# A change to a kernel

A Trainium2 kernel in Tile for eight cores. Each change is traced through the code before it is run; then its result is given, and at the end why.

## The inputs

From the reference program:

~~~python
D_MODEL = 1024
BATCH = 1
SEQ = 2048
DEPTH = 1
D_CONV = 512
CONV_K = 3
N_HEADS = 8
HEAD_DIM = 64
D_ATTN = N_HEADS * HEAD_DIM
N_IDX_HEADS = 8
IDX_DIM = 64
TOPK_MAX = 256
Q_BLOCK = 128
N_BUCKETS = 32
MAX_EXACT = 16
MAX_DISTANCE = 128
D_FF = -(-8 * D_MODEL // (3 * 256)) * 256
EPS = 1e-6
PROJ_SIZES = (
    D_CONV, D_CONV, D_CONV,
    D_ATTN, HEAD_DIM, HEAD_DIM,
    N_IDX_HEADS * IDX_DIM, IDX_DIM,
    N_IDX_HEADS,
    D_MODEL, D_MODEL,
)
N_PROJ = int(sum(PROJ_SIZES))
PROJ_SPLITS = [int(v) for v in np.cumsum(PROJ_SIZES)[:-1]]
kernel_name = "hybrid_shortconv_dsa_gated_block"
_drawn_inputs = setup_float32
def setup_float32(seed: int = 0) -> dict:
    key = jax.random.key(0)
    ks = jax.random.split(key, 16)
    f32 = jnp.float32
    nrm = lambda k, shape, scale: jax.random.normal(k, shape, f32) * scale
    return {
        "x": nrm(ks[0], (BATCH, SEQ, D_MODEL), 1.0),
        "g_mix": 1.0 + nrm(ks[1], (DEPTH, D_MODEL), 0.02),
        "w_in": nrm(ks[2], (DEPTH, D_MODEL, N_PROJ), D_MODEL ** -0.5),
        "b_gate": nrm(ks[3], (DEPTH, 2 * D_MODEL), 0.02),
        "conv_w": nrm(ks[4], (DEPTH, CONV_K, D_CONV), CONV_K ** -0.5),
        "w_branch_a": nrm(ks[5], (DEPTH, D_CONV, D_MODEL), D_CONV ** -0.5),
        "w_branch_b": nrm(ks[6], (DEPTH, D_ATTN, D_MODEL), D_ATTN ** -0.5),
        "w_out": nrm(ks[7], (DEPTH, D_MODEL, D_MODEL), D_MODEL ** -0.5),
        "rel_bias": nrm(ks[8], (N_BUCKETS, N_HEADS), 0.5),
        "g_ffn": 1.0 + nrm(ks[9], (DEPTH, D_MODEL), 0.02),
        "w_ffn_gate": nrm(ks[10], (DEPTH, D_MODEL, D_FF), D_MODEL ** -0.5),
        "w_ffn_up": nrm(ks[11], (DEPTH, D_MODEL, D_FF), D_MODEL ** -0.5),
        "w_ffn_down": nrm(ks[12], (DEPTH, D_FF, D_MODEL), D_FF ** -0.5),
        "g_final": 1.0 + nrm(ks[13], (D_MODEL,), 0.02),
    }
def setup_float32(seed=0):
    import zlib
    import numpy as np
    out = dict(_drawn_inputs(seed))
    spreads = {}
    factors = {'b_gate': 8.0, 'rel_bias': 3.096, 'g_ffn': 4.255, 'g_final': 2.743}
    for name, (base, spread) in spreads.items():
        noise = np.random.default_rng([zlib.crc32(name.encode()), seed]).standard_normal(out[name].shape)
        drawn = base * np.exp(spread * noise) if base else spread * noise
        out[name] = __import__('jax').numpy.asarray(drawn.astype(out[name].dtype))
    for name, factor in factors.items():
        out[name] = (out[name] * factor).astype(out[name].dtype)
    return out
def setup_inputs():
    return {k: jnp.asarray(v).astype(jnp.bfloat16) for k, v in setup_float32(0).items()}
~~~

## The kernel

This version passes the check below. Lines that stand in the diff are not repeated here, as marked.

~~~python
import math
import numpy as np
import ml_dtypes
import concourse.bass as bass
from concourse import mybir
BF = mybir.dt.bfloat16
F32 = mybir.dt.float32
F16 = mybir.dt.float16
ALU = mybir.AluOpType
AF = mybir.ActivationFunctionType
AX = mybir.AxisListType
S, D, H, DFF, TOPK = 2048, 1024, 8, 2816, 256
NFB = DFF // 128
EPS = 1e-6
BIG = 1e30
N_ITER = 10
GROUPS = [list(range(8))]
def input_shard_spec():
    return {}
def _bucket(n):
    n = np.maximum(n, 0)
    with np.errstate(divide="ignore"):
        large = 16 + (
            np.log(np.maximum(n, 1).astype(np.float32) / np.float32(16))
            / np.float32(math.log(8.0))
            * np.float32(16)
        ).astype(np.int32)
    return np.where(n < 16, n, np.minimum(large, 31))
def _tables():
    u = np.arange(-124, 260)
    oh = np.zeros((4, 32, u.size), np.float32)
    for i in range(4):
        bk = _bucket(i + 128 - u)
        oh[i] = bk[None, :] == np.arange(32)[:, None]
    oh = oh.reshape(128, u.size).astype(ml_dtypes.bfloat16)
    t = np.arange(S)
    n = (t + 1).astype(np.float64)
    big = n > TOPK
    k = np.where(big, TOPK, 1)
    tok = np.zeros((S, 8), np.float32)
    ncols = np.where(t < 1024, 1024.0, 2048.0)
    tok[:, 0] = ncols / n
    tok[:, 1] = np.sqrt((k - 1) / (n - k + 1)) * 1.001 + 1e-3
    tok[:, 2] = np.sqrt((n - k) / k) * 1.001 + 1e-3
    tok[:, 3] = np.where(big, 3e38, -1e20)
    tok[:, 4] = np.where(big, 1e-30, 1e6)
    tok[:, 5] = (t >= 2).astype(np.float32)
    pad = np.zeros((1, 15 * 128), np.float32)
    pad[:, : 7 * 128] = -BIG
    tri = np.where(np.arange(128)[None, :] > np.arange(128)[:, None], -BIG, 0.0)
    return oh, tok, pad.astype(ml_dtypes.bfloat16), tri.astype(ml_dtypes.bfloat16)
def kernel(tc, ins, outs):
    nc = tc.nc
    V, A, G, PE, SP = nc.vector, nc.scalar, nc.gpsimd, nc.tensor, nc.sync
    out = outs[0]
    x = ins["x"][0]
    w_in = ins["w_in"][0].rearrange("(c p) n -> p c n", p=128)
    wa_d = ins["w_branch_a"][0].rearrange("(c p) n -> p c n", p=128)
    wb_d = ins["w_branch_b"][0].rearrange("(c p) n -> p c n", p=128)
    wo_d = ins["w_out"][0].rearrange("(c p) n -> p c n", p=128)
    wg_d = ins["w_ffn_gate"][0].rearrange("(c p) n -> p c n", p=128)
    wu_d = ins["w_ffn_up"][0].rearrange("(c p) n -> p c n", p=128)
    wd_d = ins["w_ffn_down"][0].rearrange("(c p) n -> p c n", p=128)
    oh_np, tok_np, pad_np, tri_np = _tables()
    oh_d = nc.inline_tensor(oh_np, name="oh_tab")
    tok_d = nc.inline_tensor(tok_np, name="tok_tab")
    pad_d = nc.inline_tensor(pad_np, name="pad_tab")
    tri_d = nc.inline_tensor(tri_np, name="tri_tab")
    id_d = nc.inline_tensor(np.eye(128, dtype=np.float32).astype(ml_dtypes.bfloat16), name="id_tab")
    pid = nc.partition_id()
    from contextlib import ExitStack
    with ExitStack() as st:
        const = st.enter_context(tc.sbuf_pool(name="const", bufs=1))
        wp = st.enter_context(tc.sbuf_pool(name="wp", bufs=7))
        big = st.enter_context(tc.psum_pool(name="big", bufs=2))
        acc = st.enter_context(tc.psum_pool(name="acc", bufs=4))
        dram = st.enter_context(tc.tile_pool(name="dram", bufs=1, space=bass.MemoryType.DRAM))
        def cst(shape, dt, name):
            return const.tile(shape, dt, name=name)
        def pacc(shape=(128, 512), dt=F32):
# ... lines 81 to 144 stand in the diff
            rms(xs[s][:], gmix, hs[s][:], 128, f"m{s}")
            tp = pacc([128, 8, 128], BF)
            for c in range(8):
                PE.transpose(tp[:, c, :], hs[s][:, 128 * c : 128 * c + 128], ident[:])
            A.copy(hTv[:, :, s, 2:130], tp[:])
        rms(xh[:], gmix, hh[:], 4, "mh")
        tp = pacc([128, 8, 4], BF)
        for c in range(8):
            PE.transpose(tp[:, c, :], hh[:, 128 * c : 128 * c + 128], ident[0:4, 0:4])
        V.tensor_copy(hTv[:, :, :, 0:2], tp[:].rearrange("p c (s t) -> p c s t", s=2))
        def mm_cols(ps, wt, lo, n, halo=False):
            for c in range(8):
                PE.matmul(ps, wt[:, c, lo : lo + n], hT[:, c, :] if halo else hTv[:, c, :, 2:130], start=c == 0, stop=c == 7)
        mine = at([64, 3, 256], BF, "mine")
        every = at([64, 8, 3, 256], BF, "every", tag="T0")
        for i, lo in ((1, 640), (0, 0), (2, 64)):
            ps = pacc([64, 256])
            mm_cols(ps[:], w_kvi, lo, 64)
            (A.copy if i == 1 else V.tensor_copy)(mine[:, i, :], ps[:])
        cc_cm = tc.collective(replica_groups=GROUPS, shared_outs=[every[:]], sems=1)
        cc = cc_cm.__enter__()
        inc = cc.remote_dma_broadcast_einops(
            every[:].rearrange("p r i t -> p r (i t)"), mine[:].rearrange("p i t -> p (i t)"),
            remote_sem=cc.sems[0], repeat="R p f -> S p R f")
# ... lines 169 to 175 stand in the diff
            V.tensor_copy(iqT[:, b, :], ps[:])
        diag = at([128, 2, 8, 128], BF, "diag")
        iwt = at([128, 2, 8], F32, "iwt")
        for s in range(2):
            ps = pacc([128, 8])
            for c in range(8):
                PE.matmul(ps[:], hTv[:, c, s, 2:130], w_kvi[:, c, 704:712], start=c == 0, stop=c == 7)
# ... lines 183 to 188 stand in the diff
            A.mul(qT[:, b, :], ps[:], 0.125)
        rdiff = cst([128, 8], F32, "rdiff")
        rhi = cst([128, 8], BF, "rhi")
        rlo = cst([128, 8], BF, "rlo")
        V.tensor_tensor(rdiff[:], rel4[:], r31[:], ALU.subtract)
        V.tensor_copy(rhi[:], rdiff[:])
        V.tensor_tensor(rlo[:], rdiff[:], rhi[:], ALU.subtract)
        bd = cst([128, 2, 4, 8], BF, "bd")
        V.memset(bd[:], 0.0)
        for i in range(4):
            V.tensor_copy(bd[32 * i : 32 * i + 32, 0, i, :], rhi[32 * i : 32 * i + 32, :])
            V.tensor_copy(bd[32 * i : 32 * i + 32, 1, i, :], rlo[32 * i : 32 * i + 32, :])
        biasT = at([128, 2, 2, 2, 4, 128], BF, "biasT")
        for j in range(2):
            for q in range(4):
                ps = pacc([128, 8, 2, 4, 8])
                for g in range(8):
                    tg = 8 * q + g
                    o = 124 + 128 * (1 - j) - 4 * tg
                    PE.matmul(ps[:, g], ohs[:, o : o + 128], bd[:].rearrange("p a i h -> p (a i h)"), start=g == 0, stop=g == 7, skip_group_check=True)
                for hl in range(2):
                    for par in range(2):
                        o_ap = biasT[:, hl, j, par, :, 32 * q : 32 * q + 32].rearrange("p h (g i) -> p g i h", i=4)
                        V.tensor_copy(o_ap, ps[:, :, hl, :, par::2])
        pT = cst([128, 28], F32, "pT")
# ... lines 214 to 386 stand in the diff
            o = [pacc([128, 4, 65]) for _ in range(2)]
            for c in range(nch):
                near = nch - 1 - c
                L = pbig()
                for par in range(2):
                    Lp = L[:, 512 * par : 512 * par + 512]
# ... lines 393 to 399 stand in the diff
                A.activation(p[:].rearrange("p h t -> p (h t)"), L[:], AF.Exp)
                V.tensor_tensor(pm[:], p[:], selT[s][:, c, None, :].broadcast_to([128, 8, 128]), ALU.mult)
                for par in range(2):
# ... lines 403 to 409 stand in the diff
            ps = pacc([128, 4, 128], BF)
# ... lines 411 to 442 stand in the diff
            wg = wload(wg_d[:, :, 512 * q : 512 * q + n], 8, n)
            wu = wload(wu_d[:, :, 512 * q : 512 * q + n], 8, n)
            for b in range(0, n // 128, 2):
                pg, pu = pacc([128, 2, 256]), pacc([128, 2, 256])
                for w, p in ((wg, pg), (wu, pu)):
                    for e in range(2):
                        for c in range(8):
                            PE.matmul(p[:, e, :], w[:, c, 128 * (b + e) : 128 * (b + e) + 128], h2T[:, c].rearrange("p s t -> p (s t)"), start=c == 0, stop=c == 7)
                f = 4 * q + b
                sg = ffp.tile([128, 2, 256], F32, name="sg", tag="sg", bufs=2)
# ... lines 453 to 459 stand in the diff
                for f in range(NFB):
                    PE.matmul(ps[:, 512 * n : 512 * n + 512], ff[:, f, 128 * s : 128 * s + 128], wds[f // 4][:, f % 4, 512 * n : 512 * n + 512], start=f == 0, stop=f == NFB - 1)
            x2 = ffp.tile([128, D], F32, name=f"x2{s}")
            o = ffp.tile([128, D], BF, name=f"o{s}")
# ... lines 464 to 469 stand in the diff
~~~

## The check

Each version is built for the chip and then run in the instruction-level simulator with its race detector on. The run must end, and the outputs must be finite and agree with the reference within bounds. A version can fail by a data race, a semaphore race, a deadlock, NaN or inf, wrong values, a read of memory that it has not written, or a refusal by the build. The simulator fills memory that was never written with NaN and refuses most reads of bytes that still belong to an earlier tile. Tile gives a tile its slot at its first write; tiles of one tag take their slots in the order in which the code first writes them, while other ready work may be reordered; a deadlock over slots is found when the kernel is built.

## Change 1, to the kernel above

~~~diff
--- before.py
+++ after.py
@@ -81,64 +81,68 @@
             return acc.tile(list(shape), dt, name="acc", tag="acc")
         def pbig():
             return big.tile([128, 1024], F32, name="big", tag="big")
-        xs = [cst([128, D], BF, f"x{s}") for s in range(2)]
-        xh = cst([4, D], BF, "xh")
-        ident = cst([128, 128], BF, "ident")
-        gmix = cst([128, D], BF, "gmix")
-        gffn = cst([128, D], BF, "gffn")
-        gfin = cst([128, D], BF, "gfin")
-        tok = [cst([128, 8], F32, f"tok{s}") for s in range(2)]
-        for s in range(2):
-            SP.dma_start(out=xs[s][:], in_=x[bass.ds(pid * 128 + 1024 * s, 128), :])
-        A.dma_start(out=xh[0:2, :], in_=x[bass.ds((pid * 128 + 2046) % 2048, 2), :])
-        A.dma_start(out=xh[2:4, :], in_=x[bass.ds(pid * 128 + 1022, 2), :])
-        A.dma_start(out=gmix[:], in_=ins["g_mix"][0].partition_broadcast(128))
-        A.dma_start(out=ident[:], in_=id_d[:, :])
-        for s in range(2):
-            A.dma_start(out=tok[s][:], in_=tok_d[bass.ds(pid * 128 + 1024 * s, 128), :])
+        att_cm = tc.sbuf_pool(name="att", bufs=1)
+        att = att_cm.__enter__()
+        def at(shape, dt, name, **kw):
+            return att.tile(shape, dt, name=name, **kw)
         def wload(src, c, n):
             t = wp.tile([128, c, n], BF, name="w", tag="w")
             SP.dma_start(out=t[:], in_=src)
             return t
-        att_cm = tc.sbuf_pool(name="att", bufs=1)
-        att = att_cm.__enter__()
-        def at(shape, dt, name, **kw):
-            return att.tile(shape, dt, name=name, **kw)
+        xs = [cst([128, D], BF, f"x{s}") for s in range(2)]
+        xh = at([4, D], BF, "xh", tag="T7")
+        ident = cst([128, 128], BF, "ident")
+        gmix = const.tile([128, D], BF, name="gmix", tag="gmix")
+        gffn = cst([128, D], BF, "gffn")
+        tok = [cst([128, 8], F32, f"tok{s}") for s in range(2)]
+        padrow = at([1, 1024], BF, "padrow", tag="T5")
+        ones1 = cst([1, 128], BF, "ones1")
+        tri = cst([128, 128], BF, "tri")
+        ohs = at([128, oh_np.shape[1]], BF, "ohs")
+        rel4 = cst([128, 8], BF, "rel4")
+        r31 = cst([128, 8], BF, "r31")
+        prow = cst([28, 128], BF, "prow")
+        mhalf = cst([128, 1], F32, "mhalf")
+        phalf = cst([128, 1], F32, "phalf")
+        iota8 = cst([128, 8], F32, "iota8")
+        hflag = cst([128, 1], F32, "hflag")
         w_kvi = at([128, 8, 712], BF, "w_kvi", tag="T6")
+        V.memset(mhalf[:], -0.5)
+        V.memset(phalf[:], 0.5)
+        V.memset(ones1[:], 1.0)
+        for s in range(2):
+            SP.dma_start(out=xs[s][:], in_=x[bass.ds(pid * 128 + 1024 * s, 128), :])
+        A.dma_start(out=gmix[:], in_=ins["g_mix"][0].partition_broadcast(128))
+        A.dma_start(out=ident[:], in_=id_d[:, :])
         SP.dma_start(out=w_kvi[:], in_=w_in[:, :, 2048:2760])
         w_q = wload(w_in[:, :, 1536:2048], 8, 512)
-        padrow = cst([1, 1024], BF, "padrow")
-        ones1 = cst([1, 128], BF, "ones1")
-        tri = cst([128, 128], BF, "tri")
+        w_cc = wload(w_in[:, :, 512:1024], 8, 512)
+        w_cx = wload(w_in[:, :, 1024:1536], 8, 512)
+        w_cb = wload(w_in[:, :, 0:512], 8, 512)
+        G.dma_start(out=xh[0:2, :], in_=x[bass.ds((pid * 128 + 2046) % 2048, 2), :])
+        G.dma_start(out=xh[2:4, :], in_=x[bass.ds(pid * 128 + 1022, 2), :])
+        for s in (1, 0):
+            G.dma_start(out=tok[s][:], in_=tok_d[bass.ds(pid * 128 + 1024 * s, 128), :])
         G.dma_start(out=padrow[:], in_=pad_d[:, bass.ds(pid * 128, 1024)])
         G.dma_start(out=tri[:], in_=tri_d[:, :])
-        V.memset(ones1[:], 1.0)
-        ohs = at([128, oh_np.shape[1]], BF, "ohs")
         G.dma_start(out=ohs[:], in_=oh_d[:, :])
-        rel4 = cst([128, 8], BF, "rel4")
         for i in range(4):
             G.dma_start(out=rel4[32 * i : 32 * i + 32, :], in_=ins["rel_bias"][:, :])
-        r31 = cst([128, 8], BF, "r31")
         G.dma_start(out=r31[:], in_=ins["rel_bias"][31, :].partition_broadcast(128))
-        prow = cst([28, 128], BF, "prow")
         G.dma_start(out=prow[0:12, :], in_=ins["conv_w"][0].rearrange("k (c p) -> (k c) p", p=128))
         G.dma_start(out=prow[12:28, :], in_=ins["b_gate"][0].rearrange("(c p) -> c p", p=128))
+        G.dma_start(out=hflag[:], in_=tok_d[bass.ds(pid * 128, 1), 5].partition_broadcast(128))
         G.dma_start(out=gffn[:], in_=ins["g_ffn"][0].partition_broadcast(128))
-        G.dma_start(out=gfin[:], in_=ins["g_final"][:].partition_broadcast(128))
-        mhalf = cst([128, 1], F32, "mhalf")
-        V.memset(mhalf[:], -0.5)
-        iota8 = cst([128, 8], F32, "iota8")
         G.iota(iota8[:], pattern=[[1, 8]], base=0, channel_multiplier=0, allow_small_or_imprecise_dtypes=True)
-        junk = cst([128, D], BF, "junk")
         def rms(src, gb, dst, p, tag):
             ss = cst([128, 1], F32, f"ss{tag}")
             rs = cst([128, 1], F32, f"rs{tag}")
-            A.activation(junk[:p, :], src, AF.Square, accum_out=ss[:p, :])
+            A.activation(dst, src, AF.Square, accum_out=ss[:p, :])
             V.tensor_scalar(ss[:p, :], ss[:p, :], 1.0 / D, EPS, ALU.mult, ALU.add)
             G.tensor_tensor(rs[:p, :], ss[:p, :], mhalf[:p, :], ALU.pow)
             V.scalar_tensor_tensor(dst, src, rs[:p, :], gb[:p, :], ALU.mult, ALU.mult)
         hs = [cst([128, D], BF, f"h{s}") for s in range(2)]
-        hh = cst([4, D], BF, "hh")
+        hh = at([4, D], BF, "hh", tag="T8")
         hT = cst([128, 8, 260], BF, "hT")
         hTv = hT[:].rearrange("p c (s t) -> p c s t", s=2)
         for s in range(2):
@@ -169,7 +173,6 @@
         cc.wait_inc(cc.sems[0], 16, acquire=[every[:]])
         cc_cm.__exit__(None, None, None)
         iqT = at([128, 4, 256], BF, "iqT")
-        qT = at([128, 4, 256], BF, "qT")
         for b in range(4):
             ps = pacc([128, 256])
             mm_cols(ps[:], w_kvi, 128 + 128 * b, 128)
@@ -183,6 +186,152 @@
             V.tensor_copy(iwt[:, s, :], ps[:])
             for h in range(8):
                 V.tensor_scalar(diag[:, s, h, :], ident[:], iwt[:, s, h : h + 1], None, ALU.mult)
+        NB = 23
+        vpid = nc.vector.partition_id()
+        ev = every[:].rearrange("p r i (s t) -> p i s r t", s=2)
+        wins = {}
+        def window(i):
+            li = at([128, NB * 128], BF, f"lin{i}", tag=f"TL{i}")
+            w = at([128, 2048], BF, f"win{i}")
+            G.memset(li[:, 0 : 7 * 128], 0.0)
+            for half in range(2):
+                for s in range(2):
+                    o = li[64 * half : 64 * half + 64, (7 + 8 * s) * 128 : (15 + 8 * s) * 128].rearrange("p (r t) -> p r t", t=128)
+                    (A.copy if half == 1 and s == 1 else V.tensor_copy)(o, ev[:, i, s])
+            V.tensor_copy(w[:], li[:, bass.ds(vpid * 128, 2048)])
+            wins[i] = w
+        window(1)
+        def values():
+            window(0)
+            lv = at([64, NB * 128], BF, "lv", tag="T3")
+            wv = at([64, 2048], BF, "wv", tag="T4")
+            G.memset(lv[:, 0 : 7 * 128], 0.0)
+            for s in range(2):
+                o = lv[:, (7 + 8 * s) * 128 : (15 + 8 * s) * 128].rearrange("p (r t) -> p r t", t=128)
+                A.copy(o, ev[:, 2, s])
+            V.tensor_copy(wv[:], lv[:, bass.ds(vpid * 128, 2048)])
+            vw = at([128, 16, 65], BF, "vw")
+            V.memset(vw[:, :, 64:65], 1.0)
+            for q in range(2):
+                ps = pacc([128, 8, 64], BF)
+                for g in range(8):
+                    c = 8 * q + g
+                    PE.transpose(ps[:, g, :], wv[:, 128 * c : 128 * c + 128], ident[0:64, 0:64])
+                A.copy(vw[:, 8 * q : 8 * q + 8, 0:64], ps[:])
+            return vw
+        selT = [None, None]
+        def small(name, n=1):
+            return at([128, n], F32, name)
+        raws, stats = {}, {}
+        def scores(s):
+            W = 1024 * (s + 1)
+            ng = W // 512
+            raw = at([128, W], F32, f"raw{s}", tag=("T3", "T6")[s])
+            raws[s] = raw
+            st6 = at([128, ng, 6], F32, f"st6{s}")
+            mv = small(f"mv{s}", 2)
+            for g in range(ng):
+                sc = pacc()
+                rts = []
+                for hp in range(4):
+                    d = pbig()
+                    for par in range(2):
+                        PE.matmul(d[:, 512 * par : 512 * par + 512], iqT[64 * par : 64 * par + 64, hp, 128 * s : 128 * s + 128],
+                                  wins[1][64 * par : 64 * par + 64, 512 * g : 512 * g + 512], start=True, stop=True)
+                    r = att.tile([128, 2, 512], BF, name="r", tag="r", bufs=6)
+                    if hp % 2 == 0:
+                        A.activation(r[:].rearrange("p a b -> p (a b)"), d[:], AF.Relu)
+                    else:
+                        V.tensor_scalar(r[:].rearrange("p a b -> p (a b)"), d[:], 0.0, None, ALU.max)
+                    if g == ng - 1:
+                        G.affine_select(r[:, :, 384:512], r[:, :, 384:512], pattern=[[0, 2], [-1, 128]], compare_op=ALU.is_ge, fill=0.0, base=0, channel_multiplier=1)
+                    rts.append(r)
+                for hp in range(4):
+                    for par in range(2):
+                        PE.matmul(sc[:], diag[:, s, 2 * hp + par, :], rts[hp][:, par, :], start=hp == 0 and par == 0, stop=hp == 3 and par == 1, skip_group_check=True)
+                V.bn_stats(st6[:, g, :], sc[:])
+                if g < 2:
+                    PE.matmul(sc[:], ones1[:], padrow[:, 512 * g : 512 * g + 512], start=False, stop=True, skip_group_check=True)
+                if g == ng - 1:
+                    PE.matmul(sc[:, 384:512], ident[:], tri[:], start=False, stop=True, skip_group_check=True)
+                A.copy(raw[:, 512 * g : 512 * g + 512], sc[:])
+            V.bn_aggr(mv[:], st6[:].rearrange("p g s -> p (g s)"))
+            stats[s] = mv
+        def topk(s):
+            W = 1024 * (s + 1)
+            tk, mv, raw = tok[s], stats[s], raws[s]
+            mu, e2, sd, lo, hi, wd, sa, sb = (small(f"{n}{s}") for n in ("mu", "e2", "sd", "lo", "hi", "wd", "sa", "sb"))
+            V.tensor_scalar(mu[:], mv[:, 0:1], tk[:, 0:1], None, ALU.mult)
+            V.scalar_tensor_tensor(e2[:], mv[:, 0:1], mv[:, 0:1], mv[:, 1:2], ALU.mult, ALU.add)
+            V.tensor_scalar(e2[:], e2[:], tk[:, 0:1], None, ALU.mult)
+            V.tensor_tensor(sd[:], mu[:], mu[:], ALU.mult)
+            V.tensor_tensor(e2[:], e2[:], sd[:], ALU.subtract)
+            V.tensor_scalar(e2[:], e2[:], 0.0, None, ALU.max)
+            G.tensor_tensor(sd[:], e2[:], phalf[:], ALU.pow)
+            V.tensor_scalar(lo[:], sd[:], tk[:, 1:2], -1.0, ALU.mult, ALU.mult)
+            V.tensor_tensor(lo[:], lo[:], mu[:], ALU.add)
+            V.tensor_scalar(wd[:], tk[:, 1:2], tk[:, 2:3], None, ALU.add)
+            V.tensor_scalar(wd[:], wd[:], sd[:], tk[:, 4:5], ALU.mult, ALU.add)
+            V.reciprocal(sa[:], wd[:])
+            V.tensor_scalar(sb[:], lo[:], sa[:], -1.0, ALU.mult, ALU.mult)
+            y = small(f"y{s}")
+            cnts = small(f"cn{s}", N_ITER)
+            dd = small(f"dd{s}")
+            hi_ = small(f"hy{s}")
+            if s == 1:
+                s16 = at([128, W], F16, "s16", tag="TL1")
+                j16 = at([128, W], F16, "j16", tag="T0")
+                A.activation(s16[:], raw[:], AF.Relu, bias=sb[:], scale=sa[:])
+                s32 = raw
+                A.activation(s32[:], raw[:], AF.Relu, bias=sb[:], scale=sa[:])
+                V.memset(y[:], 0.5)
+                for i in range(N_ITER):
+                    V.tensor_scalar(j16[:], s16[:], y[:], 0.0, ALU.is_ge, ALU.add, accum_out=cnts[:, i : i + 1])
+                    V.tensor_scalar(dd[:], cnts[:, i : i + 1], float(TOPK), 0.5, ALU.is_ge, ALU.subtract)
+                    V.scalar_tensor_tensor(y[:], dd[:], 2.0 ** -(i + 1), y[:], ALU.mult, ALU.add)
+                V.tensor_scalar(hi_[:], y[:], 2.0 ** -(N_ITER + 1), None, ALU.add)
+                cmp_src = s16
+            else:
+                s32 = raw
+                A.activation(s32[:], raw[:], AF.Identity, bias=sb[:], scale=sa[:])
+                j8 = at([128, W], BF, "j8", tag="T5")
+                V.memset(y[:], -0.5)
+                for i in range(N_ITER):
+                    A.activation(j8[:], s32[:], AF.Sign, bias=y[:], accum_out=cnts[:, i : i + 1])
+                    V.tensor_scalar(dd[:], cnts[:, i : i + 1], float(2 * TOPK - W), 0.5, ALU.is_ge, ALU.subtract)
+                    V.scalar_tensor_tensor(y[:], dd[:], -(2.0 ** -(i + 1)), y[:], ALU.mult, ALU.add)
+                V.tensor_scalar(hi_[:], y[:], -1.0, 2.0 ** -(N_ITER + 1), ALU.mult, ALU.add)
+                V.tensor_scalar(cnts[:], cnts[:], 0.5, float(W // 2), ALU.mult, ALU.add)
+                cmp_src = s32
+            c2 = small(f"c2{s}", N_ITER)
+            chi = small(f"chi{s}")
+            V.scalar_tensor_tensor(c2[:], cnts[:], float(TOPK), cnts[:], ALU.is_lt, ALU.mult)
+            V.tensor_reduce(chi[:], c2[:], AX.X, ALU.max)
+            V.tensor_scalar(chi[:], chi[:], -1.0, float(TOPK - 1), ALU.mult, ALU.add)
+            V.tensor_scalar(chi[:], chi[:], 7.0, None, ALU.min)
+            vm = at([128, W], F32, f"vm{s}", tag=("T5", "T0")[s])
+            v8 = small(f"v8{s}", 8)
+            V.scalar_tensor_tensor(vm[:], cmp_src[:], hi_[:], s32[:], ALU.is_lt, ALU.mult)
+            V.max(v8[:], vm[:])
+            V.scalar_tensor_tensor(v8[:], iota8[:], chi[:], v8[:], ALU.is_ge, ALU.mult)
+            thr = small(f"thr{s}")
+            V.tensor_reduce(thr[:], v8[:], AX.X, ALU.max)
+            V.tensor_tensor(thr[:], thr[:], tk[:, 3:4], ALU.min)
+            sel = at([128, W], BF, f"sel{s}", tag=("T7", "TL0")[s])
+            V.tensor_scalar(sel[:], s32[:], thr[:], None, ALU.is_ge)
+            mT = at([128, W // 128, 128], BF, f"mT{s}", tag=("T8", "T4")[s])
+            for q in range(W // 1024):
+                ps = pacc([128, 8, 128], BF)
+                for g in range(8):
+                    PE.transpose(ps[:, g, :], sel[:, 1024 * q + 128 * g : 1024 * q + 128 * g + 128], ident[:])
+                (A.copy if q == 0 else V.tensor_copy)(mT[:, 8 * q : 8 * q + 8, :], ps[:])
+            selT[s] = mT
+        scores(1)
+        vw = values()
+        scores(0)
+        topk(1)
+        topk(0)
+        qT = at([128, 4, 256], BF, "qT")
         for b in range(4):
             ps = pacc([128, 256])
             mm_cols(ps[:], w_q, 128 * b, 128)
@@ -214,173 +363,6 @@
         ps = pacc([128, 28], BF)
         PE.transpose(ps[:], prow[:], ident[0:28, 0:28])
         V.tensor_copy(pT[:], ps[:])
-        w_cc = wload(w_in[:, :, 512:1024], 8, 512)
-        w_cx = wload(w_in[:, :, 1024:1536], 8, 512)
-        w_cb = wload(w_in[:, :, 0:512], 8, 512)
-        yaT = cst([128, 4, 256], BF, "yaT")
-        for b in range(4):
-            px, pc, pb = pacc([128, 260]), pacc([128, 260]), pacc([128, 2, 128])
-            mm_cols(px[:], w_cx, 128 * b, 128, halo=True)
-            mm_cols(pc[:], w_cc, 128 * b, 128, halo=True)
-            mm_cols(pb[:], w_cb, 128 * b, 128)
-            cx = const.tile([128, 260], F32, name="cx", tag="cx", bufs=2)
-            u = const.tile([128, 2, 130], F32, name="u", tag="u", bufs=2)
-            y = const.tile([128, 2, 128], F32, name="y", tag="y", bufs=2)
-            A.copy(cx[:], px[:])
-            V.tensor_tensor(u[:].rearrange("p s t -> p (s t)"), pc[:], cx[:], ALU.mult)
-            if b == 0:
-                hflag = cst([128, 1], F32, "hflag")
-                G.dma_start(out=hflag[:], in_=tok_d[bass.ds(pid * 128, 1), 5].partition_broadcast(128))
-            V.tensor_scalar(u[:, 0, 0:2], u[:, 0, 0:2], hflag[:], None, ALU.mult)
-            V.tensor_scalar(y[:], u[:, :, 0:128], pT[:, b : b + 1], None, ALU.mult)
-            V.scalar_tensor_tensor(y[:], u[:, :, 1:129], pT[:, 4 + b : 5 + b], y[:], ALU.mult, ALU.add)
-            V.scalar_tensor_tensor(y[:], u[:, :, 2:130], pT[:, 8 + b : 9 + b], y[:], ALU.mult, ALU.add)
-            V.tensor_tensor(yaT[:, b, :].rearrange("p (s t) -> p s t", s=2), pb[:], y[:], ALU.mult)
-        NB = 23
-        lin = [at([128, NB * 128], BF, f"lin{i}", tag=f"TL{i}") for i in range(2)]
-        lv = at([64, NB * 128], BF, "lv", tag="T3")
-        win = [at([128, 2048], BF, f"win{i}") for i in range(2)]
-        wv = at([64, 2048], BF, "wv", tag="T4")
-        vpid = nc.vector.partition_id()
-        ev = every[:].rearrange("p r i (s t) -> p i s r t", s=2)
-        for i in (1, 0):
-            G.memset(lin[i][:, 0 : 7 * 128], 0.0)
-            for half in range(2):
-                for s in range(2):
-                    o = lin[i][64 * half : 64 * half + 64, (7 + 8 * s) * 128 : (15 + 8 * s) * 128].rearrange("p (r t) -> p r t", t=128)
-                    (V.tensor_copy if half == 0 else A.copy)(o, ev[:, i, s])
-            V.tensor_copy(win[i][:], lin[i][:, bass.ds(vpid * 128, 2048)])
-        G.memset(lv[:, 0 : 7 * 128], 0.0)
-        for s in range(2):
-            o = lv[:, (7 + 8 * s) * 128 : (15 + 8 * s) * 128].rearrange("p (r t) -> p r t", t=128)
-            A.copy(o, ev[:, 2, s])
-        V.tensor_copy(wv[:], lv[:, bass.ds(vpid * 128, 2048)])
-        vw = at([128, 16, 65], BF, "vw")
-        V.memset(vw[:, :, 64:65], 1.0)
-        for q in range(2):
-            ps = pacc([128, 8, 64], BF)
-            for g in range(8):
-                c = 8 * q + g
-                PE.transpose(ps[:, g, :], wv[:, 128 * c : 128 * c + 128], ident[0:64, 0:64])
-            A.copy(vw[:, 8 * q : 8 * q + 8, 0:64], ps[:])
-        selT = [None, None]
-        def small(name, n=1):
-            return at([128, n], F32, name)
-        def index(s):
-            W = 1024 * (s + 1)
-            ng = W // 512
-            tk = tok[s]
-            st6 = at([128, ng, 6], F32, f"st6{s}")
-            mv = small(f"mv{s}", 2)
-            scs = []
-            for g in range(ng):
-                sc = pacc()
-                scs.append(sc)
-                rts = []
-                for hp in range(4):
-                    d = pbig()
-                    for par in range(2):
-                        PE.matmul(d[:, 512 * par : 512 * par + 512], iqT[64 * par : 64 * par + 64, hp, 128 * s : 128 * s + 128],
-                                  win[1][64 * par : 64 * par + 64, 512 * g : 512 * g + 512], start=True, stop=True)
-                    r = att.tile([128, 2, 512], BF, name="r", tag="r", bufs=6)
-                    if hp % 2 == 0:
-                        A.activation(r[:].rearrange("p a b -> p (a b)"), d[:], AF.Relu)
-                    else:
-                        V.tensor_scalar(r[:].rearrange("p a b -> p (a b)"), d[:], 0.0, None, ALU.max)
-                    if g == ng - 1:
-                        G.affine_select(r[:, :, 384:512], r[:, :, 384:512], pattern=[[0, 2], [-1, 128]], compare_op=ALU.is_ge, fill=0.0, base=0, channel_multiplier=1)
-                    rts.append(r)
-                for hp in range(4):
-                    for par in range(2):
-                        PE.matmul(sc[:], diag[:, s, 2 * hp + par, :], rts[hp][:, par, :], start=hp == 0 and par == 0, stop=hp == 3 and par == 1, skip_group_check=True)
-                V.bn_stats(st6[:, g, :], sc[:])
-            V.bn_aggr(mv[:], st6[:].rearrange("p g s -> p (g s)"))
-            for g in range(min(2, ng)):
-                PE.matmul(scs[g][:], ones1[:], padrow[:, 512 * g : 512 * g + 512], start=False, stop=True, skip_group_check=True)
-            PE.matmul(scs[ng - 1][:, 384:512], ident[:], tri[:], start=False, stop=True, skip_group_check=True)
-            mu, e2, sd, lo, hi, wd, sa, sb = (small(f"{n}{s}") for n in ("mu", "e2", "sd", "lo", "hi", "wd", "sa", "sb"))
-            V.tensor_scalar(mu[:], mv[:, 0:1], tk[:, 0:1], None, ALU.mult)
-            V.scalar_tensor_tensor(e2[:], mv[:, 0:1], mv[:, 0:1], mv[:, 1:2], ALU.mult, ALU.add)
-            V.tensor_scalar(e2[:], e2[:], tk[:, 0:1], None, ALU.mult)
-            V.tensor_tensor(sd[:], mu[:], mu[:], ALU.mult)
-            V.tensor_tensor(e2[:], e2[:], sd[:], ALU.subtract)
-            V.tensor_scalar(e2[:], e2[:], 0.0, None, ALU.max)
-            G.tensor_tensor(sd[:], e2[:], phalf[:], ALU.pow)
-            V.tensor_scalar(lo[:], sd[:], tk[:, 1:2], -1.0, ALU.mult, ALU.mult)
-            V.tensor_tensor(lo[:], lo[:], mu[:], ALU.add)
-            V.tensor_scalar(wd[:], tk[:, 1:2], tk[:, 2:3], None, ALU.add)
-            V.tensor_scalar(wd[:], wd[:], sd[:], tk[:, 4:5], ALU.mult, ALU.add)
-            V.reciprocal(sa[:], wd[:])
-            V.tensor_scalar(sb[:], lo[:], sa[:], -1.0, ALU.mult, ALU.mult)
-            s32 = at([128, W], F32, f"s32_{s}", tag=("T3", "T6")[s])
-            for g in range(ng):
-                A.activation(s32[:, 512 * g : 512 * g + 512], scs[g][:], AF.Identity, bias=sb[:], scale=sa[:])
-            y = small(f"y{s}")
-            cnts = small(f"cn{s}", N_ITER)
-            dd = small(f"dd{s}")
-            hi_ = small(f"hy{s}")
-            if s == 1:
-                s16 = at([128, W], F16, "s16", tag="TL1")
-                for g in range(ng):
-                    V.tensor_scalar(s16[:, 512 * g : 512 * g + 512], s32[:, 512 * g : 512 * g + 512], -8.0, None, ALU.max)
-                j16 = at([128, W], F16, "j16", tag="T0")
-                V.memset(y[:], 0.5)
-                for i in range(N_ITER):
-                    V.tensor_scalar(j16[:], s16[:], y[:], 0.0, ALU.is_ge, ALU.add, accum_out=cnts[:, i : i + 1])
-                    V.tensor_scalar(dd[:], cnts[:, i : i + 1], float(TOPK), 0.5, ALU.is_ge, ALU.subtract)
-                    V.scalar_tensor_tensor(y[:], dd[:], 2.0 ** -(i + 1), y[:], ALU.mult, ALU.add)
-                V.tensor_scalar(hi_[:], y[:], 2.0 ** -(N_ITER + 1), None, ALU.add)
-                cmp_src = s16
-            else:
-                j8 = at([128, W], BF, "j8", tag="T5")
-                V.memset(y[:], -0.5)
-                for i in range(N_ITER):
-                    A.activation(j8[:], s32[:], AF.Sign, bias=y[:], accum_out=cnts[:, i : i + 1])
-                    V.tensor_scalar(dd[:], cnts[:, i : i + 1], float(2 * TOPK - W), 0.5, ALU.is_ge, ALU.subtract)
-                    V.scalar_tensor_tensor(y[:], dd[:], -(2.0 ** -(i + 1)), y[:], ALU.mult, ALU.add)
-                V.tensor_scalar(hi_[:], y[:], -1.0, 2.0 ** -(N_ITER + 1), ALU.mult, ALU.add)
-                V.tensor_scalar(cnts[:], cnts[:], 0.5, float(W // 2), ALU.mult, ALU.add)
-                cmp_src = s32
-            c2 = small(f"c2{s}", N_ITER)
-            chi = small(f"chi{s}")
-            V.scalar_tensor_tensor(c2[:], cnts[:], float(TOPK), cnts[:], ALU.is_lt, ALU.mult)
-            V.tensor_reduce(chi[:], c2[:], AX.X, ALU.max)
-            V.tensor_scalar(chi[:], chi[:], -1.0, float(TOPK - 1), ALU.mult, ALU.add)
-            V.tensor_scalar(chi[:], chi[:], 7.0, None, ALU.min)
-            vm = at([128, W], F32, f"vm{s}", tag=("T5", "T0")[s])
-            v8 = small(f"v8{s}", 8)
-            V.scalar_tensor_tensor(vm[:], cmp_src[:], hi_[:], s32[:], ALU.is_lt, ALU.mult)
-            V.max(v8[:], vm[:])
-            V.scalar_tensor_tensor(v8[:], iota8[:], chi[:], v8[:], ALU.is_ge, ALU.mult)
-            thr = small(f"thr{s}")
-            V.tensor_reduce(thr[:], v8[:], AX.X, ALU.max)
-            V.tensor_tensor(thr[:], thr[:], tk[:, 3:4], ALU.min)
-            sel = at([128, W], BF, f"sel{s}", tag=("T7", "TL0")[s])
-            V.tensor_scalar(sel[:], s32[:], thr[:], None, ALU.is_ge)
-            mT = at([128, W // 128, 128], BF, f"mT{s}", tag=("T8", "T4")[s])
-            for q in range(W // 1024):
-                ps = pacc([128, 8, 128], BF)
-                for g in range(8):
-                    PE.transpose(ps[:, g, :], sel[:, 1024 * q + 128 * g : 1024 * q + 128 * g + 128], ident[:])
-                A.copy(mT[:, 8 * q : 8 * q + 8, :], ps[:])
-            selT[s] = mT
-        phalf = cst([128, 1], F32, "phalf")
-        V.memset(phalf[:], 0.5)
-        index(1)
-        index(0)
-        w_a = wload(wa_d, 4, 1024)
-        w_g = [wload(w_in[:, :, 2760 + 512 * i : 3272 + 512 * i], 8, 512) for i in range(4)]
-        gate = cst([128, 16, 256], BF, "gate")
-        for b in range(16):
-            ps = pacc([128, 256])
-            mm_cols(ps[:], w_g[b // 4], 128 * (b % 4), 128)
-            A.activation(gate[:, b, :], ps[:], AF.Sigmoid, bias=pT[:, 12 + b : 13 + b])
-        mg = cst([128, 8, 256], BF, "mg")
-        for b in range(8):
-            ps = pacc([128, 256])
-            for c in range(4):
-                PE.matmul(ps[:], w_a[:, c, 128 * b : 128 * b + 128], yaT[:, c, :], start=c == 0, stop=c == 3)
-            V.tensor_tensor(gate[:, b, :], gate[:, b, :], ps[:], ALU.mult)
         attnT = cst([128, 4, 256], BF, "attnT")
         def attend(s):
             nch = 8 * (s + 1)
@@ -393,7 +375,7 @@
                     if near < 2:
                         for hl in range(2):
                             PE.matmul(Lp, ident[:], biasT[:, hl, near, par].rearrange("p h t -> p (h t)"), start=hl == 0, stop=False, skip_group_check=True)
-                    PE.matmul(Lp, win[0][64 * par : 64 * par + 64, 128 * c : 128 * c + 128],
+                    PE.matmul(Lp, wins[0][64 * par : 64 * par + 64, 128 * c : 128 * c + 128],
                               qT[64 * par : 64 * par + 64, :, 128 * s : 128 * s + 128], start=near >= 2, stop=True, skip_group_check=True)
                 p = att.tile([128, 8, 128], BF, name="p", tag="r", bufs=6)
                 pm = att.tile([128, 8, 128], BF, name="pm", tag="r", bufs=6)
@@ -403,7 +385,7 @@
                     for hp in range(4):
                         PE.matmul(o[par][:, hp, :], pm[:, 4 * par + hp, :], vw[:, c, :], start=c == 0 and hp == 0, stop=c == nch - 1, skip_group_check=True)
             rec = at([128, 2, 4], F32, f"rec{s}")
-            on = at([128, 4, 2, 64], BF, f"on{s}")
+            on = at([128, 4, 2, 64], BF, f"on{s}", tag="r", bufs=6)
             for par in range(2):
                 V.reciprocal(rec[:, par, :], o[par][:, :, 64])
                 V.tensor_tensor(on[:, :, par, :], o[par][:, :, 0:64], rec[:, par, :, None].broadcast_to([128, 4, 64]), ALU.mult)
@@ -411,32 +393,71 @@
             for hp in range(4):
                 PE.transpose(ps[:, hp, :], on[:, hp].rearrange("p a d -> p (a d)"), ident[:])
             V.tensor_copy(attnT[:, :, 128 * s : 128 * s + 128], ps[:])
-        attend(0)
-        attend(1)
-        att_cm.__exit__(None, None, None)
-        ffp = st.enter_context(tc.sbuf_pool(name="ffp", bufs=1))
-        w_b = wload(wb_d, 4, 1024)
-        w_o = [wload(wo_d[:, :, 512 * i : 512 * i + 512], 8, 512) for i in range(2)]
+        yaT = cst([128, 4, 256], BF, "yaT")
+        for b in range(4):
+            px, pc, pb = pacc([128, 260]), pacc([128, 260]), pacc([128, 2, 128])
+            mm_cols(px[:], w_cx, 128 * b, 128, halo=True)
+            mm_cols(pc[:], w_cc, 128 * b, 128, halo=True)
+            mm_cols(pb[:], w_cb, 128 * b, 128)
+            cx = const.tile([128, 260], F32, name="cx", tag="cx", bufs=2)
+            u = const.tile([128, 2, 130], F32, name="u", tag="u", bufs=2)
+            y = const.tile([128, 2, 128], F32, name="y", tag="y", bufs=2)
+            A.copy(cx[:], px[:])
+            V.tensor_tensor(u[:].rearrange("p s t -> p (s t)"), pc[:], cx[:], ALU.mult)
+            V.tensor_scalar(u[:, 0, 0:2], u[:, 0, 0:2], hflag[:], None, ALU.mult)
+            V.tensor_scalar(y[:], u[:, :, 0:128], pT[:, b : b + 1], None, ALU.mult)
+            V.scalar_tensor_tensor(y[:], u[:, :, 1:129], pT[:, 4 + b : 5 + b], y[:], ALU.mult, ALU.add)
+            V.scalar_tensor_tensor(y[:], u[:, :, 2:130], pT[:, 8 + b : 9 + b], y[:], ALU.mult, ALU.add)
+            V.tensor_tensor(yaT[:, b, :].rearrange("p (s t) -> p s t", s=2), pb[:], y[:], ALU.mult)
+        w_a = wload(wa_d, 4, 1024)
+        w_g = [wload(w_in[:, :, 2760 + 512 * i : 3272 + 512 * i], 8, 512) for i in range(4)]
+        pTh = cst([128, 16], F32, "pTh")
+        V.tensor_scalar(pTh[:], pT[:, 12:28], 0.5, None, ALU.mult)
+        gate = cst([128, 16, 256], BF, "gate")
+        for b in range(16):
+            ps = pacc([128, 256])
+            mm_cols(ps[:], w_g[b // 4], 128 * (b % 4), 128)
+            A.activation(gate[:, b, :], ps[:], AF.Tanh, bias=pTh[:, b : b + 1], scale=0.5)
+            if b % 4 == 3:
+                V.tensor_scalar(gate[:, b - 3 : b + 1, :], gate[:, b - 3 : b + 1, :], 0.5, 0.5, ALU.mult, ALU.add)
+        mg = cst([128, 8, 256], BF, "mg")
         for b in range(8):
             ps = pacc([128, 256])
             for c in range(4):
-                PE.matmul(ps[:], w_b[:, c, 128 * b : 128 * b + 128], attnT[:, c, :], start=c == 0, stop=c == 3)
-            t = const.tile([128, 256], F32, name="mt", tag="mt", bufs=2)
-            V.tensor_tensor(t[:], gate[:, 8 + b, :], ps[:], ALU.mult)
-            V.tensor_tensor(mg[:, b, :], t[:], gate[:, b, :], ALU.add)
-        x1 = [ffp.tile([128, D], F32, name=f"x1{s}") for s in range(2)]
-        h2T = ffp.tile([128, 8, 2, 128], BF, name="h2T")
-        for s in range(2):
-            ps = pbig()
+                PE.matmul(ps[:], w_a[:, c, 128 * b : 128 * b + 128], yaT[:, c, :], start=c == 0, stop=c == 3)
+            V.tensor_tensor(gate[:, b, :], gate[:, b, :], ps[:], ALU.mult)
+        w_b = wload(wb_d, 4, 1024)
+        w_o = [wload(wo_d[:, :, 512 * i : 512 * i + 512], 8, 512) for i in range(2)]
+        x1 = [cst([128, D], F32, f"x1{s}") for s in range(2)]
+        h2T = cst([128, 8, 2, 128], BF, "h2T")
+        def post(s):
+            sl = slice(128 * s, 128 * s + 128)
+            for b in range(0, 8, 4):
+                ps = pacc([128, 4, 128])
+                for e in range(4):
+                    for c in range(4):
+                        PE.matmul(ps[:, e, :], w_b[:, c, 128 * (b + e) : 128 * (b + e) + 128], attnT[:, c, sl], start=c == 0, stop=c == 3)
+                t = const.tile([128, 4, 128], F32, name="mt", tag="mt", bufs=1)
+                V.tensor_tensor(t[:], gate[:, 8 + b : 12 + b, sl], ps[:], ALU.mult)
+                V.tensor_tensor(mg[:, b : b + 4, sl], t[:], gate[:, b : b + 4, sl], ALU.add)
             for n in range(2):
+                ps = pacc()
                 for c in range(8):
-                    PE.matmul(ps[:, 512 * n : 512 * n + 512], mg[:, c, 128 * s : 128 * s + 128], w_o[n][:, c, :], start=c == 0, stop=c == 7)
-            V.tensor_tensor(x1[s][:], ps[:], xs[s][:], ALU.add)
+                    PE.matmul(ps[:], mg[:, c, sl], w_o[n][:, c, :], start=c == 0, stop=c == 7)
+                V.tensor_tensor(x1[s][:, 512 * n : 512 * n + 512], ps[:], xs[s][:, 512 * n : 512 * n + 512], ALU.add)
             rms(x1[s][:], gffn, hs[s][:], 128, f"f{s}")
             tp = pacc([128, 8, 128], BF)
             for c in range(8):
                 PE.transpose(tp[:, c, :], hs[s][:, 128 * c : 128 * c + 128], ident[:])
             A.copy(h2T[:, :, s, :], tp[:])
+        attend(0)
+        attend(1)
+        post(0)
+        post(1)
+        att_cm.__exit__(None, None, None)
+        gfin = const.tile([128, D], BF, name="gfin", tag="gmix")
+        G.dma_start(out=gfin[:], in_=ins["g_final"][:].partition_broadcast(128))
+        ffp = st.enter_context(tc.sbuf_pool(name="ffp", bufs=1))
         ff = ffp.tile([128, NFB, 256], BF, name="ff")
         for q in range(6):
             n = min(512, DFF - 512 * q)
@@ -453,7 +474,7 @@
                 A.activation(sg[:], pg[:], AF.Silu)
                 V.tensor_tensor(ff[:, f : f + 2, :], sg[:], pu[:], ALU.mult)
         wds = [wload(wd_d[:, 4 * q : min(4 * q + 4, NFB), :], min(4, NFB - 4 * q), 1024) for q in range(6)]
-        fin = [dram.tile([8, 128, D], BF, name=f"fin{s}") for s in range(2)]
+        fin = [ffp.tile([128, 8, D], BF, name=f"fin{s}") for s in range(2)]
         for s in range(2):
             ps = pbig()
             for n in range(2):
@@ -464,6 +485,6 @@
             V.tensor_tensor(x2[:], ps[:], x1[s][:], ALU.add)
             rms(x2[:], gfin, o[:], 128, f"o{s}")
             with tc.collective(replica_groups=GROUPS, shared_outs=[fin[s][:]], sems=1) as c2:
-                c2.remote_dma_broadcast_einops(fin[s][:], o[:], remote_sem=c2.sems[0], repeat="R p f -> S R p f")
+                c2.remote_dma_broadcast_einops(fin[s][:], o[:], remote_sem=c2.sems[0], repeat="R p f -> S p R f")
                 c2.wait_inc(c2.sems[0], 16, acquire=[fin[s][:]])
-            SP.dma_start(out=out[0, 1024 * s : 1024 * s + 1024, :], in_=fin[s][:].rearrange("r p f -> (r p) f"))
+            SP.dma_start(out=out[0, 1024 * s : 1024 * s + 1024, :].rearrange("(r p) f -> p r f", p=128), in_=fin[s][:])
~~~

### Trace

1. The hunks in order.
 - Setup: the att pool opens earlier. xh goes to tag T7, padrow to T5 and hh to T8. gmix gets its own tag. Loads move between queues. junk goes, and rms squares into `dst`.
 - qT allocation moves. window/values/scores/topk replace the lin/win block and `index`; raw scores are evacuated to SBUF (T3, T6), and s16/s32 for s=1 use Relu.
 - Conv, gate and branch-a code moves below attend. The gate becomes Tanh. on{s} joins tag "r". post(s) replaces the merge; x1 and h2T go to const.
 - gfin takes tag gmix. fin goes from DRAM to SBUF [128, 8, D], with a changed einops string and output view.

2. Tag order, by first writes in code:
 - T7: xh, then sel0. T8: hh, then mT0.
 - T5: padrow, j8, vm0. T6: w_kvi, raw1.
 - TL1: lin1, s16. TL0: lin0, sel1.
 - T3: lv, raw0. T4: wv, mT1. T0: every, j16, vm1.

 Could a later tile need its slot while an older one still has readers after it in code? w_kvi is last read by the iwt matmul `w_kvi[:, c, 704:712]`, before `scores(1)` writes raw1. padrow is last read in `scores(0)`, before `topk(0)` writes j8. `every` is last read in values() by `A.copy(o, ev[:, 2, s])`, before j16 in topk(1). wv is read by the values() transposes, before mT1. lv's only reader, the wv copy, precedes raw0. xh ends in the halo rms and hh in the halo transposes. No cycle.

3. Weight slots, tag w with 7 bufs. Loads 1 to 4 are w_q, w_cc, w_cx and w_cb; 5 is w_a; 6 to 9 are w_g. Load 8 (w_g[2]) needs w_q, read by the qT loop earlier in code. Load 9 needs w_cx, read in conv. w_b, w_o[0] and w_o[1] take the slots of w_cc, w_cb and w_g[0], all consumed above. The first FFN load takes w_g[1]'s slot. SP's blocked loads wait only on earlier code.

4. PSUM: acc holds four banks, big two tiles of two banks, eight in all. In `scores`, only one sc per group is live beside the d tiles. The old `index(1)` held four. Conv holds px, pc, pb. attend holds o[0], o[1], then ps. post holds one at a time. All fit.

5. Does `bn_stats` still see unmasked scores? For g=0 the order is eight matmuls, `V.bn_stats(st6[:, g, :], sc[:])`, the pad matmul with `start=False`, then `A.copy(raw...)`. Nothing clears the has_written bits between the groups, so the pad adds, as the Trainium skill's PSUM page describes. With s=1: g=0 and 1 take pad, g=2 none, g=3 tri. With s=0: g=0 pad, g=1 pad and tri. All columns are masked before the copy.

6. Relu for s=1: does clipping lose the threshold? Every token there has n above 256. lo is the lower bound of the k-th value, so that value maps to at least 0. y starts at 0.5 and moves by 0.25, 0.125 and so on; its tested values stay above 0, so masked columns at 0 are never counted. vm's zero fill lies below the sought values. `s16` is computed from raw before `s32 = raw` is overwritten in place on the same engine, and Tile tracks the write after read. For s=0 Identity remains, so the -1e20 floor still admits small t and excludes -1e30-scaled masks as before.

7. Windows: 896 zero columns, s=0 fills 896 to 1920, s=1 fills 1920 to 2944 = 23·128. At vpid 0 the slice is 0..2048; at 7 it is 896..2944, within bounds and written. For half=1, s=0 the copy moves to V with input at partition 0 and output at 64: one input, both starts on quadrant boundaries. The skill's Vector page forms its hang rule only from two SBUF inputs, so this copy is outside it. wins[1] is set before scores(1), wins[0] before attend.

8. Is rms safe with `dst` as scratch? Square writes dst with an accumulator output, then the final multiply reads src and overwrites dst. Sources xs, xh, x1, x2 differ from dst. hh is [4, D] and p is 4.

9. Gate: 0.5·tanh(0.5x + 0.5b) + 0.5 equals the sigmoid. pTh is written from pT[:, 12:28], which precedes it. The affine runs at b = 3, 7, 11, 15 over four blocks, so all 16 are done before branch a multiplies. bf16 rounding of tanh costs about 0.001 after halving.

10. post: ps [128,4,128] F32 is 2048 bytes, one bank. Each e finishes c=0..3 before the next `start`; clearing bits leaves finished data. At b=0 and 4, gate slices 8..11 and 12..15 pair with 0..3 and 4..7. x1 halves 0..511 and 512..1023 are both written before rms.

11. Space, bytes per partition.
 - const: xs 4096, ident 256, gmix/gffn 4096, tok 64, ones1/tri 512, rel4/r31/prow 320, four smalls 128, hs 4096, hT 4160, rdiff/rhi/rlo/bd/pT 352, attnT/yaT 4096, cx/u/y 6272, pTh 64, gate 8192, mg 4096, mt 2048, x1 8192, h2T 4096, ss/rs 448: 55584.
 - wp: 7·8192 = 57344.
 - att: T0 12288, T3 5888, T4 4096, T5 4096, T6 11392, T7/T8 4096, TL 11776, win 8192, vw 2080, mine 1536, iqT/qT 4096, diag 4096, iwt 64, ohs 768, biasT 8192, r 12288, smalls 1440: 96384.

 The total is 209312 against about 212992; it fits by 3680. ffp: 11264 + 4096 + 8192 + 4096 + 32768 = 60416, below att.

12. Could a peer write fin while this core still reads att bytes there? `shared_outs=[fin[s][:]]` declares the tile to the collective, whose peers wait for ready signals. `every` takes the same "R p f -> S p R f" form with the same count 16. `acquire=[fin[s][:]]` precedes the SP store, and "(r p) f -> p r f" puts row 128r + p from fin[p, r]. gfin follows gmix's last reader, the halo rms.

13. No fault stands. The riskiest new access is the remote write into SBUF fin over former att bytes, closed by `shared_outs` and `c2.wait_inc(c2.sems[0], 16, acquire=...)`. The space margin is thin but positive. The forecast is a pass.

Verdict before the run: it passes the check (chance of passing: 80 in 100).

### Result

The version passed the check.

## Why change 1 passed

A near version deadlocked:

~~~text
concourse.bass_interp.DeadlockException: Deadlock detected!
Tile w_1100 (needed by I-1101, InstDMACopy from kernel.py::90) is waiting for a slot of tag 'w' (without tag= or offset=, a tile's tag is its name) of pool 'wp' (bufs=7); all of that tag's slots are held by w_1094, w_1096, w_1098, w_146, w_148, w_150, w_152.
Tile j16_583 (needed by I-587, InstTensorScalarPtr from kernel.py::271) is waiting for a slot of tag 'T0' of pool 'att' (bufs=1); all of that tag's slots are held by every_224.
If the tiles on a line above must be live at the same time, raise bufs= for their tag or give some of them another tag.
[cut]
~~~

From that version to this one:

~~~diff
--- before.py
+++ after.py
@@ -202,4 +202,22 @@
             wins[i] = w
         window(1)
+        def values():
+            window(0)
+            lv = at([64, NB * 128], BF, "lv", tag="T3")
+            wv = at([64, 2048], BF, "wv", tag="T4")
+            G.memset(lv[:, 0 : 7 * 128], 0.0)
+            for s in range(2):
+                o = lv[:, (7 + 8 * s) * 128 : (15 + 8 * s) * 128].rearrange("p (r t) -> p r t", t=128)
+                A.copy(o, ev[:, 2, s])
+            V.tensor_copy(wv[:], lv[:, bass.ds(vpid * 128, 2048)])
+            vw = at([128, 16, 65], BF, "vw")
+            V.memset(vw[:, :, 64:65], 1.0)
+            for q in range(2):
+                ps = pacc([128, 8, 64], BF)
+                for g in range(8):
+                    c = 8 * q + g
+                    PE.transpose(ps[:, g, :], wv[:, 128 * c : 128 * c + 128], ident[0:64, 0:64])
+                A.copy(vw[:, 8 * q : 8 * q + 8, 0:64], ps[:])
+            return vw
         selT = [None, None]
         def small(name, n=1):
@@ -310,4 +328,5 @@
             selT[s] = mT
         scores(1)
+        vw = values()
         scores(0)
         topk(1)
@@ -318,20 +337,4 @@
             mm_cols(ps[:], w_q, 128 * b, 128)
             A.mul(qT[:, b, :], ps[:], 0.125)
-        window(0)
-        lv = at([64, NB * 128], BF, "lv", tag="T3")
-        wv = at([64, 2048], BF, "wv", tag="T4")
-        G.memset(lv[:, 0 : 7 * 128], 0.0)
-        for s in range(2):
-            o = lv[:, (7 + 8 * s) * 128 : (15 + 8 * s) * 128].rearrange("p (r t) -> p r t", t=128)
-            A.copy(o, ev[:, 2, s])
-        V.tensor_copy(wv[:], lv[:, bass.ds(vpid * 128, 2048)])
-        vw = at([128, 16, 65], BF, "vw")
-        V.memset(vw[:, :, 64:65], 1.0)
-        for q in range(2):
-            ps = pacc([128, 8, 64], BF)
-            for g in range(8):
-                c = 8 * q + g
-                PE.transpose(ps[:, g, :], wv[:, 128 * c : 128 * c + 128], ident[0:64, 0:64])
-            A.copy(vw[:, 8 * q : 8 * q + 8, 0:64], ps[:])
         rdiff = cst([128, 8], F32, "rdiff")
         rhi = cst([128, 8], BF, "rhi")
~~~

The fragile place is tag T0 of `att` (bufs=1), which holds `every`, then `j16`, then `vm1`. Tile's rule decides it: tiles of one tag are first written in code order, and a slot is freed only after its tile's last reader.

The last readers of `every` are `window(0)` and `A.copy(o, ev[:, 2, s])`, both inside `values()`. The line `vw = values()`, before `scores(0)` and `topk(1)`, puts them ahead of `j16`.

The near version had the same statements after the qT loop, hence after `topk(1)`. Its message names the pair: `j16_583` waits for T0, "held by every_224". The rest of the cycle is not in the printed part of the message but is readable in the code. `window(0)` writes `lin0` into TL0, which comes after `sel1` in that order. `sel1` needs the threshold from the counts that the `j16` instruction accumulates. So `every` cannot be released before `j16`, nor `j16` start before `every` goes.

The `w_1100` line is likely a consequence: by load order it is `w_g[2]`, needing the slot of `w_q`. Its readers, the qT matmuls, write `acc` tiles that come in code order after the `acc` tiles of the transposes in `topk(1)`, which need `sel1`.

The old kernel was protected because its lin/lv block stood before `index(1)`.

On a chip. No chip run of this version is shown, and a pass in the simulator leaves that open.

The trace in hindsight. The forecast was right. Step 2 decided it: "`every` is last read in values() by `A.copy(o, ev[:, 2, s])`, before j16 in topk(1)" is the order whose reversal stopped the near version. It lists lin0 before sel1 under TL0 without testing that pair, though this pair closes the near version's cycle. Step 3's load order fits the message: `w_1100` is the eighth load, with seven held.

One clause of step 7 is too broad: the Vector page's hang rule asks for two SBUF inputs in different quadrants only of the first instruction, and a one-input copy in a 2-port mode can be the second. The conclusion holds, because no Vector instruction in the printed code has two SBUF tensor inputs that start in different quadrants. No step's conclusion fails. The sums in step 11 recount to 55584, 57344, 96384 and 209312, leaving 3680.

Step 12 leans on ready signals whose code is not printed. The pass settles the space doubt and, for the simulator only, the SBUF `fin` doubt.

To carry over. When a block that holds a tile's last reads is moved past the first write of the next tile of that tag, list both tiles' readers and the tags those readers' own outputs need. With bufs=1, a reader whose output slot follows a result of the waiting tile closes a cycle.
